# A change to a kernel

A Trainium2 kernel in raw Bass. Each change is traced through the code before it is run; then its result is given, and at the end why.

## The inputs

From the reference program:

~~~python
D_MODEL = 1024
BATCH = 1
SEQ = 512
DEPTH = 2
N_EVEN = (DEPTH + 1) // 2
N_ODD = DEPTH // 2
HGRN_HEADS = 4
HGRN_DK = 128
HGRN_DV = 128
HGRN_QK_WIDTH = HGRN_HEADS * HGRN_DK
HGRN_V_WIDTH = HGRN_HEADS * HGRN_DV
HGRN_CHUNK = 32
S5_WIDTH = D_MODEL // 2
S5_GROUP = 16
S5_GROUPS = S5_WIDTH // S5_GROUP
S5_STATE = 64
EVEN_PROJ = 2 * HGRN_QK_WIDTH + 2 * HGRN_V_WIDTH + S5_WIDTH
EVEN_MIX = HGRN_V_WIDTH + S5_WIDTH
GDN_HEADS = 8
GDN_DK = 128
GDN_DV = 128
GDN_QK = GDN_HEADS * GDN_DK
GDN_V = GDN_HEADS * GDN_DV
GDN_CONV = 4
GDN_CHUNK = 64
ODD_PROJ = 2 * GDN_QK + 2 * GDN_V + 2 * GDN_HEADS
PEER_HEADS = 8
PEER_NKEYS = 128
PEER_EXPERTS = PEER_NKEYS * PEER_NKEYS
PEER_DKEY = 256
PEER_DHALF = PEER_DKEY // 2
PEER_TOPK = 16
PEER_BLOCK = 128
RMS_EPS = 1e-6
L2_EPS = 1e-6
kernel_name = 'hybrid_hgrn2_s5_gdn_peer'
~~~

The reference program's inputs, by name, type and shape:

~~~text
x: float32 [1, 512, 1024]
norm_mix_w: float32 [2, 1024]
norm_ffn_w: float32 [2, 1024]
norm_out_w: float32 [1024]
ev_in_w: float32 [1, 1024, 2560]
ev_out_w: float32 [1, 1024, 1024]
hgrn_lb: float32 [2, 512]
hgrn_gn_w: float32 [1, 128]
s5_a_re: float32 [1, 32, 64]
s5_a_im: float32 [1, 32, 64]
s5_log_dt: float32 [1, 32]
s5_b_re: float32 [1, 32, 64, 16]
s5_b_im: float32 [1, 32, 64, 16]
s5_c_re: float32 [1, 32, 16, 64]
s5_c_im: float32 [1, 32, 16, 64]
s5_d: float32 [1, 32, 16]
s5_glu_w: float32 [1, 512, 512]
od_in_w: float32 [1, 1024, 4112]
od_out_w: float32 [1, 1024, 1024]
gdn_conv_w: float32 [1, 4, 3072]
gdn_a_log: float32 [1, 8]
gdn_dt_bias: float32 [1, 8]
gdn_gn_w: float32 [1, 128]
peer_wq: float32 [2, 1024, 2048]
peer_sub_keys: float32 [2, 2, 128, 128]
peer_u: float32 [2, 16384, 1024]
peer_v: float32 [2, 16384, 1024]
~~~

## The kernel

This version passes the check below. Parts that the changes do not touch are left out, as marked.

~~~python
import math
from contextlib import ExitStack
import concourse.bass as bass
from concourse import mybir
F32 = mybir.dt.float32
I32 = mybir.dt.int32
U32 = mybir.dt.uint32
ALU = mybir.AluOpType
ACT = mybir.ActivationFunctionType
AX = mybir.AxisListType
P = 128
D = 1024
T = 512
DC = D // P
TT = T // P
HG = 4
HC = 32
NCH = T // HC
ST = 16
GH = 8
PH = 8
NK = 128
TOPK = 16
E = NK * NK
EPS = 1e-6
HGRN_SCALE = 128 ** -0.5
GDN_SCALE = 128 ** -0.5
TWO_PI_HI = 6.28125
TWO_PI_LO = 6.283185307179586 - 6.28125
ROUND = 12582912.0
LOWEST = -3.0e38
ROOT_SET = "natural_log_exp_and_others"
NS = 8
NS_LONG = 15
PAIRS = 4
HEADS = PH * TT
GT = 2 * P
ROUNDS = 2 * HEADS
ROUTE_SLOT = 9
NSLOT = 4
SMALL = [("norm_w", 5 * DC), ("s5_are", ST), ("s5_aim", ST), ("s5_ldt", ST), ("s5_d", 4),
         ("lb", 8), ("gn", 2), ("conv", 96), ("ab", 16), ("ba_w", DC * 16), ("keys", 4 * NK)]
SMALL_AT = {}
_at = 0
for _n, _w in SMALL:
    SMALL_AT[_n] = (_at, _w)
    _at += _w
NSMALL = _at
ARENA = 42888
class Chain:
    def __init__(self, eng, sem):
        self.eng, self.sem, self.base, self.k = eng, sem, 0, 0
    def link(self, ins):
        self.k += 1
        ins.then_inc(self.sem, 1)
        self.eng.wait_ge(self.sem, self.base + self.k)
QUERY_AT = {1: (226, 242, 265, 270, 201, 210, 219, 235), 2: (482, 498, 521, 526, 472, 477, 487, 492)}
def query_at(gi, q):
    if gi in QUERY_AT:
        return QUERY_AT[gi][q]
    r = (-2, 14, 30, 46)[gi] + q
    return 16 * r + (8 if r == 0 else 9 if r % 8 == 0 and r > 0 else 2)
QUERIES = sorted(((gi, q) for gi in range(4) for q in range(PH)), key=lambda x: query_at(*x))
QUERY_N = {x: n for n, x in enumerate(QUERIES)}
def kept_apart(gi, q):
    return gi in QUERY_AT and q >= 4
def head_in_at(g, hd):
    return 13 + 25 * hd if g else (-167, -152, -119, -107)[hd]
def head_at(g, hd):
    return head_in_at(1, hd) + 5 if g else (-139, -132, -112, -100)[hd]
def state_at(g, st):
    return 6 + 7 * st if g else 4 * st - 134
def proj_at(g, x):
    if x[0] != "u":
        return head_in_at(g, x[0]) + 3 * x[1]
    return 1 + 3 * x[1] if g else (-170, -155, -128, -123)[x[1]]
PROJ = [("u", i) for i in range(4)] + [(hd, j) for hd in range(HG) for j in range(4)]
PROJ_N = {(g, x): 20 * g + n for g in range(2) for n, x in enumerate(sorted(PROJ, key=lambda x: proj_at(g, x)))}
def mixed_at(g):
    return state_at(g, ST) + 2
def first_at(m):
    return (264, 524)[m]
def spread(part):
    raw, at, by, rest, slots = SPREAD[part]
    def slot(t):
        now = at + (t - raw) * by
        return now if now < rest else now + slots
    return slot
SPREAD = {"even": (1, 8, 1.05, math.inf, 0), 0: (264, 264, 1.0, math.inf, 0), 1: (524, 524, 1.07, 637, 8)}
def back_at(m, p):
    return first_at(m) + 32 + 6 * m + 34 * p
def front_at(m, p):
    return back_at(m, p - 1) + 7 if p else first_at(m) + 11 + 6 * m
def z_at(m, c):
    if m == 0:
        return back_at(0, 3) + (14 + 1.5 * c if c < 3 else 35 + 1.5 * (c - 3))
    return first_at(1) + 11 + (2 * c if c < 4 else 10 + 3 * (c - 4))
def z_banks(m):
    return (0, 1, 2, 3) if m else (0, 1, 0, 1)
def gated(n):
    return n if n <= 4 else n + 4
def front_step(p):
    return 3 if p else 2.5
def out_at(gi):
    return (0, 126, z_at(0, DC) + 2, back_at(1, 3) + 34)[gi]
LONG_FROM = 47 * TOPK
def slot_of(at):
    return at % NS if at < LONG_FROM else (at - LONG_FROM) % NS_LONG
SLOT_BEFORE, SLOT_USE = {}, {}
_uses = {}
for _i in range(ROUNDS * TOPK):
    _held = _uses.setdefault(slot_of(_i), [])
    SLOT_BEFORE[_i] = _held[-1] if _held else None
    SLOT_USE[_i] = len(_held) + 1
    _held.append(_i)
def block_of(k):
    return 2 * (k // 8) + k % 2
def rows_at(t, i):
    return TOPK * PH * t + (-7, -5.5, -4, -2.5, 0.5, 2, 3.5, 5)[i]
def finish_at(t, i):
    late = {0: 28, 2: 7, 4: 12}.get(t, 0)
    return TOPK * (PH * t + 8) + (6, 7, 8.5)[i] + late
def out_step(gi):
    return (0, 2.5, 1.5, 1.5)[gi]
def out_slot(gi):
    return spread(("even", 0, 1)[gi - 1])
def g_slot(g):
    return spread("even") if g else None
def weight_order():
    todo = []
    for g in range(2):
        for x in PROJ:
            at = x[1] if x[0] == "u" else (8, 4, 12, 16)[x[1]] + x[0]
            todo.append((spread("even")(proj_at(g, x)) if g else proj_at(g, x), 1, "e_mm", PROJ_N[g, x], at))
    for gi in range(4):
        for q in range(PH):
            for c in range(2):
                todo.append((query_at(gi, q) + 1.5 * c, 0, "q_mm", QUERY_N[gi, q] * 2 + c,
                             (28, 84)[gi // 2] + 2 * q + c))
        if gi:
            for c in range(8):
                todo.append((out_slot(gi)(out_at(gi) + out_step(gi) * c), 1, "o_mm", 8 * (gi - 1) + c, (20, 76)[gi // 2] + c))
    for m in range(2):
        for p in range(4):
            for i in range(6):
                todo.append((spread(m)(front_at(m, p) + front_step(p) * i), 1, "m_mm", (4 * m + p) * 6 + i,
                             44 + 8 * (i // 2) + 2 * p + i % 2))
    todo.sort()
    return todo
WROUND = [int(x[0] // TOPK) for x in weight_order()]
WEIGHTS = [x[2:] for x in weight_order()]
WSLOT = {(x[0], x[1]): n for n, x in enumerate(WEIGHTS)}
def side_order():
    todo = [(-10, "q", 0, -1), (-9, "sc", 0, -1), (-8, "q", 0, -2), (-7, "sc", 0, -2), (4.5, "q", 0, 0), (6.7, "sc", 0, 0)]
    for gi in range(4):
        for q in range(PH):
            if gi or q > 1:
                todo += [(query_at(gi, q) + 1.5, "q", gi, q), (query_at(gi, q) + 4.5, "sc", gi, q)]
    for t in range(1, 2 * TT):
        todo += [(rows_at(t, i), "x", t, i) for i in range(8)]
    for t in range(2 * TT):
        todo += [(finish_at(t, i), "hy", t, i) for i in range(3)]
    todo.sort()
    return [x[1:] for x in todo]
SIDE = {x: n for n, x in enumerate(side_order())}
SIDE_MM = {}
_n = 0
for _x in SIDE:
    _n += _x[0] != "q"
    SIDE_MM[_x] = _n
def states_before(n):
    return 2 * min(n, 4) + max(n - 4, 0)
class Paced:
    def __init__(self, start, steps, slot=None):
        self.start, self.steps, self.slot = start, steps, slot or (lambda t: t)
        self.due = self.slot(start)
    def upto(self, now):
        while self.due <= now:
            step = next(self.steps, None)
            self.due = math.inf if step is None else self.slot(self.start + step)
def trunk(nc, xT, wall, glu_w, s5_b, s5_bt, s5_c, small, uv_tab, out):
    ctx = ExitStack()
    with ctx:
        def sb(name, shape, dt=F32):
            return ctx.enter_context(nc.sbuf_tensor(name, shape, dt))
        def sem(name):
            return ctx.enter_context(nc.semaphore(name))
        h = sb("h", [P, DC, T])
        wring = sb("wring", [P, NSLOT, DC, P])
        scr = sb("scr", [P, 4, T])
        consts = sb("consts", [P, NSMALL])
        ident = sb("ident", [P, P])
        mean_d = sb("mean_d", [P, P])
        mean_h = sb("mean_h", [P, P])
        ones = sb("ones", [P, P])
        maskc = sb("maskc", [P, P])
        mask32 = sb("mask32", [P, P])
        iota16 = sb("iota16", [P, TOPK])
        cols = sb("cols", [P, 640])
        rt = sb("rt", [P, T])
        sel = sb("sel", [P, 164])
        arena = sb("arena", [P, ARENA])
        xps = [ctx.enter_context(nc.psum_tensor(f"xps{i}", [P, 2, T], F32)) for i in range(2)]
        ps = [xps[i // 2][:, i % 2, :] for i in range(4)]
        ps += [ctx.enter_context(nc.psum_tensor(f"ps{i}", [P, T], F32)) for i in range(4, 8)]
        def region(at, *shape):
            n = 1
            for x in shape:
                n *= x
            assert at + n <= ARENA, (at, n)
            v = arena[:, at:at + n]
            if len(shape) == 2:
                return v.rearrange("p (a b) -> p a b", a=shape[0])
            if len(shape) == 3:
                return v.rearrange("p (a b c) -> p a b c", a=shape[0], b=shape[1])
            return v
        def small_in(name):
            a, w = SMALL_AT[name]
            return consts[:, a:a + w]
        norm_w = small_in("norm_w").rearrange("p (n k) -> p n k", k=DC)
        conv_w = small_in("conv").rearrange("p (c j) -> p c j", j=4)
        ba_w = small_in("ba_w").rearrange("p (k m) -> p k m", m=16)
        keys = small_in("keys").rearrange("p (l c k) -> p l c k", l=2, c=2)
        gn_col = small_in("gn")
        eps_col = cols[:, 0:1]
        tab_c, tab_s = region(28160, ST, P), region(30208, ST, P)
        bw, baw = region(32256, 2, 4, P), region(33280, 2, 4, P)
        uT = region(34304, 4, GT)
        mixh = region(35328, HG, GT)
        turn_x, turn_y, turn_b = (region(36352 + GT * i, GT) for i in range(3))
        sg = region(36352, 4, GT)
        cw = region(37640, 4, ST, 32)
        k0 = region(39688, 4, P)
        m32 = region(42632, GT)
        lanes0 = region(15872, 8 * 258)
        bT, abT = region(18432, 2, 4, P), region(19456, 2, 4, P)
        tab_t = region(20480, 2, ST * 64)
        prod = [region(22528 + T * i, ST, 32) for i in range(4)]
        bmask = region(24576, P)
        glu_w2 = [region(13824, 4, T), region(26112, 4, T)]
        hstate = scr[:, 3, :].rearrange("p (a b) -> p a b", a=HG)
        halves = scr[:, :, :].rearrange("p a (b t) -> p (a b) t", b=2)
        halves1 = region(0, DC, GT)
        first_w = [region(9728 + 1024 * c if c < 4 else 17920 + 1024 * c, DC, P) for c in range(DC)]
        first_sq2 = [region(40200 + 1024 * t, DC, P) for t in range(2)]
        turn_pair = cols[:, 480:512].rearrange("p (s w) -> p s w", w=2)
        turn_back = cols[:, 512:544].rearrange("p (s w) -> p s w", w=2)
        x_last = cols[:, 544:576].rearrange("p (s w) -> p s w", w=2)
        z_first, z_tmp = cols[:, 12:14], cols[:, 14:16]
        totH = cols[:, 576:608].rearrange("p (h c) -> p h c", h=HG)
        lbv, oml, noml = cols[:, 48:52], cols[:, 52:56], cols[:, 56:60]
        def head_buf(g, hd, i, n=GT):
            at = (40200 if g else 2432 * hd) + GT * i
            return arena[:, at:at + n]
        def head_q(g, hd):
            return head_buf(g, hd, 0)
        def head_cum(g, hd):
            return head_buf(g, hd, 1)
        def head_att(g, hd):
            return head_buf(g, hd, 2)
        def head_key(g, hd):
            return head_buf(g, hd, 4)
        def head_ke(g, hd):
            return head_buf(g, hd, 5)
        def head_kd(g, hd):
            return head_buf(g, hd, 6)
        def head_v(g, hd):
            return head_buf(g, hd, 7)
        def head_gate(g, hd):
            return head_buf(g, hd, 3)
        def head_tok(g, hd):
            return head_buf(g, hd, 4, 2 * GT).rearrange("p (x t d) -> p x t d", x=2, t=2)
        def head_state(g, hd, c):
            return head_buf(g, hd, 6, 7 * P)[:, P * c - P:P * c] if c else hstate[:, hd, :]
        def head_banks(g, hd):
            return (ps[4], ps[5]) if g == 0 and hd % 2 else (ps[0], ps[1])
        def u_bank(g, i):
            return ps[i % 2 if g else 6][:, 0:GT]
        def drive_bank(g, st):
            return ps[2 if g or st % 2 == 0 else 7][:, 0:GT]
        def lane(g, st):
            at = 258 * (st % 2) + 37120 if g else 258 * (st % 8) + 15872
            return arena[:, at:at + 258].rearrange("p (w t) -> p w t", w=2)
        def by_pairs(q):
            return uT[:, q, :].rearrange("p (t e) -> p e t", e=2)
        sc = region(0, PH + 2, 2 * NK)
        xrep = region(2560, 4, D)
        ycur = region(6656, D)
        ysq = ycur.rearrange("p (k t) -> p k t", k=DC)
# ... lines 290 to 294 left out
        def pair_row(at, part):
            n = slot_of(at)
            row = ring[:, n, :] if n < NS else ring_more[:, n - NS, :]
            return row[:, D * part:D * part + D]
        def whole_row(at):
            n = slot_of(at)
            return ring[:, n, :] if n < NS else ring_more[:, n - NS, :]
# ... lines 302 to 328 left out
        def raw_in(i):
            return raw[i][:, 0:518].rearrange("p (e t) -> p e t", e=2)
        def heads2(x):
            return x.rearrange("p (e t) -> p e t", e=2)
        def tiles4(x):
            return x.rearrange("p (j x) -> p j x", j=4)
        def tl(j):
            return slice(P * j, P * j + P)
        def own_tokens(gi):
            return slice(GT * (gi % 2), GT * (gi % 2) + GT)
        def rcol(i, n, dt=F32):
            return cols[:, i:i + n].bitcast(dt) if dt is not F32 else cols[:, i:i + n]
# ... lines 341 to 351 left out
        def score_rows(t, q):
            if t % 2 == 0 and kept_apart(t // 2, q):
                return sc_apart[:, q - 4, :]
            return sc[:, 2 + q if t % 2 else q % 2, :]
        def in_blocks(x):
            return x.unsqueeze(1).unsqueeze(3).to_broadcast([P, 2, TOPK, 2])
# ... lines 358 to 380 left out
        def s5t(i, w):
            return tab_t[:, i, 0:ST * w].rearrange("p (a b) -> p a b", a=ST)
# ... lines 383 to 386 left out
            def load(n):
                if n >= NSLOT:
                    before = WEIGHTS[n - NSLOT]
                    sp.wait_ge(s[before[0]], before[1] + 1)
                sp.dma_start(wring[:, n % NSLOT, :, :], wall[WEIGHTS[n][2]]).then_inc(w_arrived[n % NSLOT], 16)
# ... lines 392 to 407 left out
            def store(t):
                sp.wait_ge(s["tile_normed"], t - 1)
                sp.dma_start(out[:, :, P * (t - TT):P * (t - TT) + P], ysq).then_inc(s["out_stored"], 16)
            def load_z(chunks):
                for c in chunks:
                    sp.dma_start(z_w[c], wall[68 + c]).then_inc(s["z_loaded"], 16)
# ... lines 414 to 483 left out
            def norm_sum(g):
                for k in range(DC):
                    if k % 4 == 0:
                        pe.wait_ge(s["sq_ready"], 2 * g + k // 4 + 1)
                    mm = pe.matmul(ps[(2, 6)[g]][:, 0:GT], mean_d[:, :], (halves, halves1)[g][:, k, :], start=(k == 0),
                                   stop=(k == DC - 1))
                mm.then_inc(s["sum_ready"], 1)
            pe.wait_ge(s["const_pool"], 1)
            norm_sum(0)
            def second_norm():
                pe.wait_ge(s["u_ready"], 4)
                norm_sum(1)
                yield 0
            def weights(stream, count, half, o, rhs, first=True):
                n = WSLOT[stream, count]
                if half == 0:
                    pe.wait_ge(w_arrived[n % NSLOT], 16 * (n // NSLOT + 1))
                for k in range(4 * half, 4 * half + 4):
                    mm = pe.matmul(o, wring[:, n % NSLOT, k, :], rhs[k], start=(first and k == 0),
                                   stop=(k == DC - 1), skip_group_check=True)
                if half:
                    mm.then_inc(s[stream], 1)
            side = ps[7]
            def side_free(key):
                if SIDE[key]:
                    pe.wait_ge(s["side_done"], SIDE[key])
            def query(gi, q, c):
                if c == 0:
                    side_free(("q", gi, q))
                    pe.wait_ge(s["xn_ready"], gi + 1)
                for half in range(2):
                    weights("q_mm", QUERY_N[gi, q] * 2 + c, half, side[:, GT * c:GT * c + GT],
                            [xn[:, k, :] for k in range(DC)])
            def scores(gi, q):
                side_free(("sc", gi, q))
                for j in range(4):
                    mm = pe.matmul(side[:, tl(j)], pq[:, j % 2, tl(j // 2)], keys[:, gi // 2, j % 2, :],
                                   start=(j == 0), stop=(j == 3), skip_group_check=True)
                mm.then_inc(s["side_mm"], 1)
            def first_tile_rows(i):
                pe.wait_ge(s["xn_first"], 1)
                if i >= 2:
                    pe.wait_ge(s["rows_done"], i - 1)
                for k in range(4):
                    for e in range(4):
                        mm = pe.matmul(ps[i % 2][32 * e:32 * e + 32, tl(k)], xn[:, 4 * (i % 2) + k, 32 * (i // 2):32 * (i // 2) + 32],
                                       ident[:, :], start=True, stop=True, skip_group_check=True)
                mm.then_inc(s["rows_mm"], 1)
            def to_rows(t, i):
                side_free(("x", t, i))
                pe.wait_ge(s["xn_ready"], t // 2 + 1)
                at = P * (t % 2) + 32 * (i // 2)
                for k in range(4):
                    for e in range(4):
                        mm = pe.matmul(side[32 * e:32 * e + 32, tl(k)], xn[:, 4 * (i % 2) + k, at:at + 32], ident[:, :],
                                       start=True, stop=True, skip_group_check=True)
                mm.then_inc(s["side_mm"], 1)
            def across(g):
                pe.wait_ge(s["ids_found"], g + 1)
                if g:
                    pe.wait_ge(s["ids_ready"], g)
                    pe.wait_ge(s["gate_found"], g)
                for e in range(4):
                    mm = pe.matmul(ps[6][32 * e:32 * e + 32, 0:2 * TOPK], place,
                                   mine[:, :, 4 * e:4 * e + 4, :].rearrange("p x n j -> p x (n j)"), start=True,
                                   stop=True, skip_group_check=True)
                mm.then_inc(s["ids_mm"], 1)
# ... lines 551 to 565 left out
                def residual(i, o):
                    for k in range(4 * i, 4 * i + 4):
                        pe.matmul(o[:, tl(k % 4)], ident[:, :], h[:, k, tl(t % TT)], start=(k % 4 == 0), stop=False,
                                  skip_group_check=True)
# ... lines 570 to 586 left out
            def proj(g, x, half, o):
                weights("e_mm", PROJ_N[g, x], half, o, [hm[:, k, :] for k in range(DC)])
# ... lines 589 to 619 left out
                def drive(st):
                    q, jj, n = st // 4, st % 4, ST * g + st
                    r = slice(32 * jj, 32 * jj + 32)
                    if jj == 0:
                        pe.wait_ge(s["u_ready"], 4 * g + q + 1)
                    pe.wait_ge(s["s5_xy"], n)
                    o = drive_bank(g, st)
                    for i in range(2):
                        for e, w in enumerate((baw, bw)):
                            mm = pe.matmul(o[:, tl(i)], w[r, i, q, :], by_pairs(q)[r, e, :], start=(e == 0),
                                           stop=(e == 1), skip_group_check=True)
                    mm.then_inc(s["s5_bu"], 1)
# ... lines 632 to 734 left out
            def first_rows(t, half, chunks):
                banks = ((ps[0], ps[1]), (ps[2], ps[4]))[t]
                for c in chunks:
                    if half == 0:
                        pe.wait_ge(s["first_w"], 16 * (4 if c < 4 else DC))
                    for k in range(4 * half, 4 * half + 4):
                        mm = pe.matmul(banks[c // 4][:, tl(c % 4)], first_w[c][:, k, :], mix[0][k][:, tl(t)],
                                       start=(c % 4 == 0 and k == 0), stop=(k == DC - 1), skip_group_check=True)
                    if half and c % 4 == 3:
                        mm.then_inc(s["first_mm"], 1)
            def first_sum(t):
                for k in range(DC):
                    if k % 4 == 0:
                        pe.wait_ge(s["hsq_ready"], 2 * t + k // 4 + 1)
                    mm = pe.matmul(ps[(3, 5)[t]][:, 0:P], mean_d[:, :], first_sq2[t][:, k, :], start=(k == 0),
                                   stop=(k == DC - 1))
                mm.then_inc(s["hsum"], 1)
            def first_query(hd):
                side_free(("q", 0, -1 - hd))
                pe.wait_ge(s["xn_first"], 1)
                for c in range(2):
                    n = WSLOT["q_mm", 2 * hd + c]
                    pe.wait_ge(w_arrived[n % NSLOT], 16 * (n // NSLOT + 1))
                    for k in range(DC):
                        mm = pe.matmul(side[:, GT * c:GT * c + P], wring[:, n % NSLOT, k, :], xn[:, k, tl(0)],
                                       start=(k == 0), stop=(k == DC - 1), skip_group_check=True)
                mm.then_inc(s["q_first"], 1)
            def first_scores(hd):
                side_free(("sc", 0, -1 - hd))
                for j in range(2):
                    mm = pe.matmul(side[:, tl(j)], pq[:, j, 0:P], keys[:, 0, j, :], start=(j == 0), stop=(j == 1),
                                   skip_group_check=True)
                mm.then_inc(s["side_mm"], 1)
# ... lines 768 to 786 left out
                def part(ks, n):
                    o = ps[(6, 5)[n // 2]][:, GT * (n % 2):GT * (n % 2) + GT]
                    for k in ks:
                        mm = pe.matmul(o, glu_w2[0][:, k, P * n:P * n + P], uT[:, k, :], start=(n % 2 + k == 0),
                                       stop=(k == 3), skip_group_check=True)
                    return mm
# ... lines 793 to 810 left out
            def glu(g):
                pe.wait_ge(s["s5_gelu"], 3)
                pe.wait_ge(s["glu_loaded"], 32)
                for n in range(4):
                    o = ps[2 + n // 2][:, GT * (n % 2):GT * (n % 2) + GT]
                    for k in range(4):
                        mm = pe.matmul(o, glu_w2[1][:, k, P * n:P * n + P], uT[:, k, :], start=(k == 0), stop=(k == 3),
                                       skip_group_check=True)
                    if n % 2:
                        mm.then_inc(s["s5_glu"], 1)
                        if n == 1:
                            yield 1
# ... lines 823 to 1092 left out
            def squares(g):
                act.wait_ge(x_loaded[g], 16)
                for i in range(2):
                    act.activation((halves, halves1)[g][:, 4 * i:4 * i + 4, :], h[:, 4 * i:4 * i + 4, own_tokens(g)],
                                   ACT.Square).then_inc(s["sq_ready"], 1)
            def norm_root(g):
                act.preload_act_table_set(ROOT_SET)
                act.wait_ge(s["sum_ready"], g + 1)
                root = (trt, nrt)[g]
                own.link(act.activation(root, ps[(2, 6)[g]][:, 0:GT], ACT.Ln, bias=eps_col))
                act.activation(root, root, ACT.Exp, scale=-0.5).then_inc(s["root_ready"], 1)
            def second_norm():
                act.wait_ge(s["mixh_ready"], 1)
                squares(1)
                yield 12
                norm_root(1)
# ... lines 1109 to 1121 left out
            def mark(ins):
                own.k += 1
                ins.then_inc(own.sem, 1)
            def settled():
                act.wait_ge(own.sem, own.base + own.k)
            def query(gi, q):
                act.wait_ge(s["q_mm"], QUERY_N[gi, q] * 2 + 2)
                act.activation(pq, side[:, :].rearrange("p (c t) -> p c t", c=2), ACT.Copy).then_inc(s["side_done"], 1)
            def scores(gi, q):
                act.wait_ge(s["side_mm"], SIDE_MM["sc", gi, q])
                if kept_apart(gi, q):
                    act.wait_ge(s["ids_ready"], 2 * PH * gi - PH + q + 1)
                elif q > 1:
                    act.wait_ge(s["ids_ready"], 2 * PH * gi + q - 1)
                elif gi:
                    act.wait_ge(s["ids_ready"], 2 * PH * (gi - 1) + PH + q + 1)
                for t in range(2):
                    m = act.activation(score_rows(2 * gi + t, q), side[:, GT * t:GT * t + GT], ACT.Copy)
                m.then_inc(s["side_done"], 1)
            def first_tile_rows(i):
                act.wait_ge(s["rows_mm"], i + 1)
                act.activation(xrep[:, i // 2, T * (i % 2):T * (i % 2) + T], ps[i % 2][:, :],
                               ACT.Copy).then_inc(s["rows_done"], 1)
            def to_rows(t, i):
                act.wait_ge(s["side_mm"], SIDE_MM["x", t, i])
                act.wait_ge(s["dot_done"], PH * TOPK * t - TOPK + 8 * (i // 4) + 7 + i // 2 % 2)
                act.activation(xrep[:, i // 2, T * (i % 2):T * (i % 2) + T], side[:, :],
                               ACT.Copy).then_inc(s["side_done"], 1)
            def soft(g):
                act.wait_ge(s["soft_in"], g + 1)
                act.activation(soft_e, sel_v, ACT.Exp, bias=soft_m, accum_out=soft_s).then_inc(s["soft_exp"], 1)
# ... lines 1153 to 1167 left out
            def y_rows(t):
                act.wait_ge(s["v_free"], (t + 1) * PH * TOPK)
                if t > TT:
                    act.wait_ge(s["out_stored"], 16 * (t - TT))
                for i in range(2):
                    m = act.activation(ycur[:, T * i:T * i + T], ps[4 + i][:, :], ACT.Copy)
                m.then_inc(s["y_copied"], 1)
# ... lines 1175 to 1188 left out
            def decay_rate():
                act.activation(na, small_in("ab")[:, 0:GH], ACT.Exp).then_inc(s["s5_trig_exp"], 1)
            def u_rows(g):
                for i in range(4):
                    yield proj_at(g, ("u", i)) - proj_at(g, ("u", 0)) + 3
                    act.wait_ge(s["e_mm"], PROJ_N[g, ("u", i)] + 1)
                    act.activation(uT[:, i, :], u_bank(g, i), ACT.Copy).then_inc(s["u_ready"], 1)
            def pair_weights():
                for i in range(2):
                    act.wait_ge(s["ab_tr"], i + 1)
                    act.activation(baw[:, i], ps[(2, 7)[i]][:, :].rearrange("p (q t) -> p q t", q=4),
                                   ACT.Copy).then_inc(s["baw_ready"], 1)
                yield 0
# ... lines 1202 to 1248 left out
            def first_glu():
                act.wait_ge(s["s5_ysum"], 3)
                act.activation(uT[:, 0:3, :], uT[:, 0:3, :], ACT.Gelu).then_inc(s["s5_gelu"], 1)
                yield 12.5
                act.wait_ge(s["s5_ysum"], 4)
                act.activation(uT[:, 3, :], uT[:, 3, :], ACT.Gelu).then_inc(s["s5_gelu"], 1)
                for i in range(2):
                    yield 14 + i
                    act.wait_ge(s["s5_glu"], i + 1)
                    act.activation(sg[:, 2 * i:2 * i + 2, :], heads2(ps[(6, 5)[i]][:, :]),
                                   ACT.Sigmoid).then_inc(s["s5_sig"], 1)
            def first_norm(t):
                for i in range(2):
                    act.wait_ge(s["out_added"], 2 * t + i + 1)
                    act.activation(first_sq2[t][:, 4 * i:4 * i + 4, :], h[:, 4 * i:4 * i + 4, tl(t)],
                                   ACT.Square).then_inc(s["hsq_ready"], 1)
                act.preload_act_table_set(ROOT_SET)
                act.wait_ge(s["hsum"], t + 1)
                act.wait_ge(s["hm_ready"], 4)
                own.link(act.activation(nrt[:, tl(t)], ps[(3, 5)[t]][:, 0:P], ACT.Ln, bias=eps_col))
                act.activation(nrt[:, tl(t)], nrt[:, tl(t)], ACT.Exp, scale=-0.5).then_inc(s["h_root"], 1)
            def first_query(hd):
                act.wait_ge(s["q_first"], hd + 1)
                act.activation(pq[:, :, 0:P], side[:, :].rearrange("p (c t) -> p c t", c=2)[:, :, 0:P],
                               ACT.Copy).then_inc(s["side_done"], 1)
            def first_scores(hd):
                act.wait_ge(s["side_mm"], SIDE_MM["sc", 0, -1 - hd])
                act.activation(sc[:, hd, :], side[:, 0:GT], ACT.Copy).then_inc(s["side_done"], 1)
            def two_heads():
                act.wait_ge(s["q_mm"], 4)
                act.activation(pq, side[:, :].rearrange("p (c t) -> p c t", c=2), ACT.Copy).then_inc(s["side_done"], 1)
                yield 1.5
                act.wait_ge(s["side_mm"], SIDE_MM["sc", 0, 0])
                act.activation(sc[:, 2:4, :], side[:, :].rearrange("p (g k) -> p g k", g=2),
                               ACT.Copy).then_inc(s["side_done"], 1)
            def glu(g):
                act.wait_ge(s["s5_ysum"], 8)
                act.activation(uT, uT, ACT.Gelu).then_inc(s["s5_gelu"], 1)
                for i in range(2):
                    yield 2.5 + i
                    act.wait_ge(s["s5_glu"], 2 * g + i + 1)
                    act.activation(sg[:, 2 * i:2 * i + 2, :], heads2(ps[2 + i][:, :]),
                                   ACT.Sigmoid).then_inc(s["s5_sig"], 1)
# ... lines 1292 to 1341 left out
            def z_in(m):
                for i in range(4):
                    yield z_at(m, 2 * i + 1) - z_at(m, 0) + 1.5
                    act.wait_ge(s["z_mm"], 8 * m + 2 * i + 2)
                    if m:
                        act.wait_ge(s["o_mm"], 16)
                        dst = zT[:, 2 * i:2 * i + 2, :]
                    else:
                        if i >= 2:
                            act.wait_ge(s["mix1_ready"], 4 + i - 1)
                        dst = heads2(z_gate[i % 2])
                    act.activation(dst, heads2(ps[z_banks(m)[i]][:, :]), ACT.Silu).then_inc(s["z_done"], 1)
# ... lines 1354 to 1420 left out
            def out_rows(gi):
                z = out_step(gi)
                for i in range(4):
                    yield 2 * z * i + z + 3
                    act.wait_ge(s["out_added"], 4 * gi + i + 1)
                    act.activation(heads2(hsq[gi - 1][i]), h[:, 2 * i:2 * i + 2, own_tokens(gi)],
                                   ACT.Square).then_inc(s["hsq_ready"], 1)
                yield 8 * z + 5.5
                act.preload_act_table_set(ROOT_SET)
                act.wait_ge(s["hsum"], gi + 2)
                own.link(act.activation(nrt, ps[2][:, 0:GT], ACT.Ln, bias=eps_col))
                act.activation(nrt, nrt, ACT.Exp, scale=-0.5).then_inc(s["h_root"], 1)
# ... lines 1433 to 1504 left out
            def norm_apply(n, root, src, dst, ks):
                for k in ks:
                    m = stt(dst[:, k, :], src[:, k, :], norm_w[:, n, k:k + 1], root, ALU.mult, ALU.mult)
                return m
# ... lines 1509 to 1545 left out
            def mixer_in(g):
                dve.wait_ge(s["root_ready"], g + 1)
                if g:
                    dve.wait_ge(s["e_mm"], 20)
                for i in range(2):
                    norm_apply(0, (trt, nrt)[g], h[:, :, own_tokens(g)], hm,
                               range(4 * i, 4 * i + 4)).then_inc(s["hm_ready"], 1)
# ... lines 1553 to 1589 left out
            def spread32(x):
                return x.unsqueeze(2).to_broadcast([P, ST, 32])
            def times(re, im, x_re, x_im):
                for n, (x, y) in enumerate(((re, x_re), (im, x_im), (re, x_im), (im, x_re))):
                    mm = tt(prod[n], x, spread32(y), ALU.mult)
                link(mm)
# ... lines 1596 to 1630 left out
                def total(q):
                    dve.wait_ge(s["s5_y"], ST * g + 4 * q + 4)
                    stt(by_pairs(q), by_pairs(q), small_in("s5_d")[:, q:q + 1], heads2(ps[3][:, 0:GT]), ALU.mult,
                        ALU.add).then_inc(s["s5_ysum"], 1)
# ... lines 1635 to 1730 left out
            def glu(g):
                yield 4
                for i in range(2):
                    dve.wait_ge(s["s5_sig"], 2 * g + (2 if g else i + 1))
                    x = uT[:, 2 * i:2 * i + 2, :]
                    mm = tt(x, x, sg[:, 2 * i:2 * i + 2, :], ALU.mult)
                    if i or g == 0:
                        mm.then_inc(s["mixu_ready"], 1)
                if g == 0:
                    mixer_in(1)
            def first_added(t):
                banks = ((ps[0], ps[1]), (ps[2], ps[4]))[t]
                for i in range(2):
                    dve.wait_ge(s["first_mm"], 2 * t + i + 1)
                    x = h[:, 4 * i:4 * i + 4, tl(t)]
                    tt(x, x, tiles4(banks[i][:, :]), ALU.add).then_inc(s["out_added"], 1)
            def first_apply(t):
                dve.wait_ge(s["h_root"], t + 1)
                dve.wait_ge(s["out_added"], 2 * t + 2)
                norm_apply(1, nrt[:, tl(t)], h[:, :, tl(t)], xn[:, :, tl(t)],
                           range(DC)).then_inc(s[("xn_first", "xn_ready")[t]], 1)
            def mark(ins):
                own.k += 1
                ins.then_inc(own.sem, 1)
            def settled():
                dve.wait_ge(own.sem, own.base + own.k)
# ... lines 1757 to 1833 left out
            def across(g):
                dve.wait_ge(s["ids_mm"], g + 1)
                ts(ids[g % 2], ps[6][:, 0:TOPK], float(g // HEADS * E), None, ALU.add).then_inc(s["ids_ready"], 1)
                dve.tensor_copy(gate[g % 2], ps[6][:, TOPK:2 * TOPK]).then_inc(s["gate_found"], 1)
            def dot(g, k):
                at = g * TOPK + k
                if g == 0 and k % 8 < 2:
                    dve.wait_ge(s["rows_done"], 2 * block_of(k) + 2)
                elif g % PH == 0 and k % 8 < 2:
                    dve.wait_ge(s["side_done"], SIDE["x", g // PH, 2 * block_of(k) + 1] + 1)
                dve.wait_ge(arrived[slot_of(at)], 16 * SLOT_USE[at])
                u = pair_row(at, 0)
                dve.tensor_tensor_reduce(u, u, xrep[:, block_of(k), :], 1.0, 0.0, ALU.mult, ALU.add,
                                         dots[g % 2][:, k:k + 1]).then_inc(s["dot_done"], 1)
# ... lines 1848 to 1932 left out
            def update(dst, mask, src):
                return dve.copy_predicated(tiles4(dst), mask.bitcast(U32).unsqueeze(1).to_broadcast([P, 4, P]),
                                           tiles4(src))
# ... lines 1936 to 1983 left out
            def z_in(m):
                for i in range(4):
                    yield max(z_at(0, 2 * i + 1) + 2, back_at(0, 3) + 33.5) - z_at(0, 0)
                    dve.wait_ge(s["z_done"], i + 1)
                    dve.wait_ge(s["mix1_ready"], 4 + i)
                    z = zT[:, 2 * i:2 * i + 2, :]
                    tt(z, z, heads2(z_gate[i % 2]), ALU.mult).then_inc(s["mix1_ready"], 1)
# ... lines 1991 to 2050 left out
def host_layout(i):
    import numpy as np
    f = {k: np.asarray(v) for k, v in i.items()}
    def chunks(w):
        k, n = w.shape
        return w.reshape(k // P, P, n // P, P).transpose(2, 1, 0, 3)
    def rows(w, c):
        return np.moveaxis(w.reshape((c, P) + w.shape[1:]), 0, 1)
# ... lines 2059 to 2073 left out
    ab = np.tile(np.concatenate([f["gdn_a_log"][0], f["gdn_dt_bias"][0]]), (P, 1))
# ... lines 2075 to 2093 left out
def kernel(**inputs):
# ... lines 2095 to 2099 left out
    args = [nc.dram_tensor(n, a.shape, mybir.dt.from_np(a.dtype), kind="ExternalInput").ap()
            for n, a in arrays.items()]
    out = nc.dram_tensor("out", (P, DC, T), F32, kind="ExternalOutput").ap()
# ... lines 2103 to 2107 left out
~~~

## The check

Each version is built for the chip and then run in the instruction-level simulator with its race detector on. The run must end, and the outputs must be finite and agree with the reference within bounds. A version can fail by a data race, a semaphore race, a deadlock, NaN or inf, wrong values, a read of memory that it has not written, or a refusal by the build. The simulator fills memory that was never written with NaN and refuses most reads of bytes that still belong to an earlier tile. The race detector takes semaphore waits and drains, with what follows from them, as order. Queue order serves between TensorE's matmuls and transposes, except in the row-tile case below; on another engine it does not order a compute instruction's write after an earlier compute instruction's read, whatever the distance. It also counts as data races, when nothing orders them, two engines on one PSUM bank and 32-partition quadrant, reads included; two matmuls from different row tiles of one tiling mode into one bank and quadrant; and two Pool instructions in which different Q7 cores both read or both write the same 16 partitions, the cores being counted from each operand's start partition. A wait on an engine's compute instruction covers its earlier compute instructions. Most reads of SBUF or PSUM bytes last written under another tensor's name are refused, padding included.

## Change 1, to the kernel above

~~~diff
--- before.py
+++ after.py
@@ -54,7 +54,7 @@
         self.k += 1
         ins.then_inc(self.sem, 1)
         self.eng.wait_ge(self.sem, self.base + self.k)
-QUERY_AT = {1: (226, 242, 265, 270, 201, 210, 219, 235), 2: (482, 498, 521, 526, 472, 477, 487, 492)}
+QUERY_AT = {1: (226, 242, 265, 270, 201, 210, 219, 235), 2: (482, 498, 517.5, 522.5, 477, 487, 492, 527.5)}
 def query_at(gi, q):
     if gi in QUERY_AT:
         return QUERY_AT[gi][q]
@@ -86,7 +86,7 @@
         now = at + (t - raw) * by
         return now if now < rest else now + slots
     return slot
-SPREAD = {"even": (1, 8, 1.05, math.inf, 0), 0: (264, 264, 1.0, math.inf, 0), 1: (524, 524, 1.07, 637, 8)}
+SPREAD = {"even": (1, 8, 1.05, math.inf, 0), 0: (264, 264, 1.02, 380, 8), 1: (524, 524, 1.07, 637, 8)}
 def back_at(m, p):
     return first_at(m) + 32 + 6 * m + 34 * p
 def front_at(m, p):
~~~

### Trace

1. Hunks.
 - `QUERY_AT[2]`: q0 and q1 stay at 482 and 498. q2 goes 521→517.5, q3 526→522.5, q4 472→477, q5 477→487, q6 487→492, q7 492→527.5. It feeds `QUERIES`, `QUERY_N`, `weight_order`, `side_order`; bank ps[7] (`side`), `pq`, `sc`, `sc_apart`, `side_done`, `q_mm`.
 - `SPREAD[0]`: factor 1.0→1.02, with 8 more slots from 380 on. It feeds `out_slot(2)` and the `m_mm` times of m=0; semaphores `m_mm`, `o_mm`.

2. Hunk 2: does the first layer-1 query still follow its input? back_at(0,3)=264+32+102=398, z_at(0,8)=398+35+7.5=440.5, so out_at(2)=442.5. The last output chunk is raw 453: 264+189·1.02=456.8, plus 8 gives 464.8. The norm on ScalarE is at raw 442.5+17.5=460, slot 471.9. The first query of gi=2 is now q4 at 477, later than that, so `pe.wait_ge(s["xn_ready"], gi + 1)` has its producer scheduled earlier. Moving q4 off 472 matches the slower spread. `weight_order` uses the same spread function, so the load order follows.

3. Weight ring. `QUERY_N` comes from sorting by `query_at`, and `WSLOT`, `WEIGHTS` and the `q_mm` counts derive from it. New order for gi=2: q4, q0, q5, q6, q1, q2, q3, q7. Consistent.

4. ScalarE `scores` waits. For q≥4: `2 * PH * gi - PH + q + 1`, so q4 waits 29 at 482, q5 30 at 492, q6 31 at 497, q7 32 at 532.5. These are heads 28 to 31, needed in rounds that begin at 448 to 496, so q7 is easier than before. For q2: 33 at 522.5; for q3: 34 at 527.5, formerly 531. Does q3 block? Head 33's rows are used from slot 528, so its ids must come before that; the exact place of `across(33)` is left out. After q3, the next side item is q7 at 527.5, whose `side_free` needs q3's copy. This remains tight and undecided.

5. Order in the side bank. `side_order` puts "q" at query_at+1.5 and "sc" at +4.5. The neighbours at the boundary of tile 4:
 - rows_at(4,i)=512+(-7 … 5): the last is "x" at 517.
 - finish_at(3,i)=16·32+(6, 7, 8.5): "hy" at 518, 519, 520.5, since `late` has no entry for 3.
 - q2: "q" at 519, "sc" at 522.
 At the tie at 519, "hy" sorts before "q". The side order becomes x(4,7), hy(3,0), hy(3,1), q(2,2), hy(3,2), sc(2,2).

6. Does the TensorE issue order agree? `weight_order` places a query's c=0 at query_at and c=1 at +1.5, so `query(2,2,0)` is paced at 517.5. It begins `if c == 0: side_free(("q", gi, q))`, which is `pe.wait_ge(s["side_done"], SIDE[key])`. `SIDE["q",2,2]` counts hy(3,0) and hy(3,1) as already drained. Those two need TensorE work first (`SIDE_MM` counts every non-"q" item), paced at 518 and 519, behind c=0 on the same queue. TensorE would wait for copies of results that it has not yet issued.

7. Can integer pacing hide that? `Paced.upto(now)` issues whatever has `due <= now`. With whole slots, c=0 (517.5) and hy(3,0) (518) both fall at 518, but hy(3,1) falls at 519, one slot later, and c=0 needs it too. Half slots leave it later still. The engine is blocked at its wait, and the Trainium skill gives matmuls program order, so nothing later passes it.

8. Does the unchanged timetable ever set an item inside query_at to +1.5? Old q2 at 521 followed hy at 520.5. gi=1 q2 at 265 follows finish_at(1,2)=264.5. gi=3 q2 is 16·48+9=777, after finish_at(5,2)=776.5. gi=3 q1 at 754 precedes "x" at 761. In each case no foreign side item lies in that window, so the +1.5 key matched the c=0 wait. The new 517.5 breaks this.

9. What is not visible: the TensorE loop that calls `finish` is left out, so that "hy" is issued at `finish_at` is taken from `side_order` and the spacing in step 8.

10. Weighing: hunk 2 closes by step 2, and the ids wait of q3 is only a possible trouble. The stronger finding is the cycle at 517.5: `query(2,2,0)` waits on `side_done` for hy(3,1), which sits behind it on TensorE. It does not depend on timing, and it stops the run before any output is compared. The forecast is a hang.

Verdict before the run: it deadlocks (chance of passing: 17 in 100).

### Result

The version deadlocked.

~~~text
DeadlockException: Deadlock detected!
simulate(): machine quiescent with 11 timeline(s) still parked — deadlock:
  Core 0: PE waits for ACT, ACT waits for PE.
  Core 0: PE is stuck at I-9877 (EventSemaphore, just before kernel.py:502): side_done (Sem165) is 85 and must be >= 87. ACT I-16233 (Activation, kernel.py:1180) would add 1, but comes 1 instruction after I-16232, where ACT is stuck; 60 more instructions would add to it.
  Core 0: ACT is stuck at I-16232 (Activation, kernel.py:1179): side_mm (Sem164) is 63 and must be >= 64. PE I-9895 (Matmult, kernel.py:581) would add 1, but comes 16 instructions after I-9877, where PE is stuck; 49 more instructions would add to it.
  Core 0: PL is stuck at I-2586 (RegisterMove, just before kernel.py:469): v_free (Sem174) is 516 and must be >= 518. PE I-9906 (Matmult, kernel.py:559) would add 1, but comes 24 instructions after I-9877, where PE is stuck; 507 more instructions would add to it.
  Core 0: DVE is stuck at I-23358 (TensorScalarPtr, kernel.py:1836): ids_mm (S
~~~

## Trying a fix

Step 6 found it: TensorE's `side_done` wait, 85 against 87, is `query(2,2,0)` counting hy(3,0) and hy(3,1). ScalarE's `side_mm` wait, 63 against 64, likely is hy(3,0)'s copy, whose matmul lies 16 instructions behind. q2 must follow 520.5, and q3 and q7 must keep five slots.

~~~diff
--- before.py
+++ after.py
@@ -55,5 +55,5 @@
         ins.then_inc(self.sem, 1)
         self.eng.wait_ge(self.sem, self.base + self.k)
-QUERY_AT = {1: (226, 242, 265, 270, 201, 210, 219, 235), 2: (482, 498, 517.5, 522.5, 477, 487, 492, 527.5)}
+QUERY_AT = {1: (226, 242, 265, 270, 201, 210, 219, 235), 2: (482, 498, 521, 526, 477, 487, 492, 531)}
 def query_at(gi, q):
     if gi in QUERY_AT:
~~~

At 521 the first half of q2 follows all three hy items of tile 3, so its count names only earlier work. Scores then fall at 525.5, 530.5 and 535.5, each before the next query. The early q4, q5, q6, the late q7 and the slower spread stay. The risk is q7 crossing the start of mixer 1 near 535, or a fault of the new spread that the hang hid; both look smaller than the gain. Chance of passing: 77 in 100.

The patched version passed the check.

The run confirms that the cycle is gone; the patched version was not run on a chip. The patch cures the fault in the timetable and adds no wait. It gives up the earlier q2 and q3, back at 521 and 526, and moves q7 on to 531. "must keep five slots" is too strict if read as exactly five: "sc" falls at `query_at` + 4.5, so a gap larger than five keeps the order too, if no other entry of the side bank falls anywhere from `query_at` to `query_at` + 4.5, both ends included. "The early q4, q5, q6" must not be read as moved earlier: the change set q4, q5 and q6 later, from 472, 477 and 487 to 477, 487 and 492. The line on which ScalarE waits is left out, but its count of 64 is the `SIDE_MM` of `hy(3,0)`.

## Why change 1 failed

A query's first half is paced at `query_at(gi, q)`, but `side_order` files it at `query_at(gi, q) + 1.5`, so nothing else on the side bank may fall between the two times. That rule follows from the code's semaphore counts. Before the change q2 followed `hy(3,2)` in both orders. A chip would hang too: the Trainium skill's TensorE page has matmuls start and complete in program order (not run).

The trace in hindsight. The real cause was reached, by steps 5 to 7: "TensorE would wait for copies of results that it has not yet issued." The recount gives 85 entries before `hy(3,0)`, 22 of them "q", so 63 for `side_mm`, and `SIDE["q",2,2]` is 87, as the message shows. Step 9 rested on a left-out line, that "hy" is issued at its `finish_at` time; the result fits it. Step 2's closing of the `SPREAD` change is supported, since the patched version keeps it and passes. Step 4's doubt about q3 at 522.5 stays open: the run stopped earlier, and the patched version puts q3 at 526.

To carry over. When a timetable entry moves and one list orders the issue while another, with its own offset, gives the wait count, check that no other entry of the shared bank falls between the two times.
